# A change to a kernel

A Trainium2 kernel in raw Bass. Each change is traced through the code before it is run; then its result is given, and at the end why.

## The inputs

From the reference program:

~~~python
D_MODEL = 1024
BATCH = 1
SEQ = 256
DEPTH = 1
SSM_GROUP = 16
SSM_STATE = 64
SSM_WIDTH = D_MODEL // 2
SSM_GROUPS = SSM_WIDTH // SSM_GROUP
HEAD_DIM = 64
N_HEADS = D_MODEL // HEAD_DIM
N_KV = N_HEADS // 4
HPG = N_HEADS // N_KV
ATTN_WIDTH = N_HEADS * HEAD_DIM
KV_WIDTH = N_KV * HEAD_DIM
CMP_BLOCK = 32
CMP_STRIDE = 16
CMP_HIDDEN = 4 * HEAD_DIM
SLC_BLOCK = 64
SLC_TOPK = 16
WINDOW = 512
Q_CHUNK = 64
FORCED_SCORE = 1e4
IN_WIDTH = ATTN_WIDTH + 6 * KV_WIDTH + 3 * N_HEADS + SSM_WIDTH + 2 * D_MODEL
N_GROUPS = 4
EXP_PER_GROUP = 8
N_EXPERTS = N_GROUPS * EXP_PER_GROUP
TOPK_IN_GROUP = 2
D_EXPERT = D_MODEL // 4
MOE_BLOCK = 128
EPS = 1e-6
NEG = -1e30
GRID_W = 64
CTX_LEN = 256
NA_HEADS = 8
NA_WIN_R = 8
NA_WIN_C = 16
GQA_HEADS = 8
GQA_KV_HEADS = 2
Q_BLOCK = 128
ROPE_THETA = 10000.0
N_EXPERTS_2 = 32
TOP_K = 4
D_FF = D_MODEL
SWIGLU_LIMIT = 7.0
SWIGLU_ALPHA = 1.702
EXPERT_BLOCK = 128
NORM_EPS = 1e-6
NA_WIDTH = NA_HEADS * HEAD_DIM
IN_COLS = sum(IN_SPLITS)
def setup_inputs(seed=0):
    out = dict(first_inputs(seed))
    for name, value in second_inputs(seed + 1).items():
        if name != "x":
            out[name + "_2"] = value
    return out
def setup_inputs(seed=0):
    import zlib
    import numpy as np
    out = dict(_drawn_inputs(seed))
    spreads = {}
    factors = {'ada_b': 2.86,
     'norm1_g': 8.0,
     'ssm_lam_re': 8.0,
     'ssm_lam_im': 3.211,
     'ssm_log_dt': 3.302,
     'ssm_b_re': 4.525,
     'ssm_b_im': 6.224,
     'ssm_c_re': 5.281,
     'ssm_c_im': 4.282,
     'nsa_cmp_pos': 8.0,
     'norm2_g': 2.701,
     'moe_b_group': 8.0,
     'moe_b_expert': 7.041,
     'g_pre_mix_2': 2.766,
     'g_post_ffn_2': 4.008,
     'rpb_2': 4.691,
     'g_qnorm_2': 4.212,
     'g_knorm_2': 6.384,
     'b_router_2': 3.074,
     'b_gu_2': 8.0,
     'b_dn_2': 8.0}
    for name, (base, spread) in spreads.items():
        noise = np.random.default_rng([zlib.crc32(name.encode()), seed]).standard_normal(out[name].shape)
        drawn = base * np.exp(spread * noise) if base else spread * noise
        out[name] = __import__('jax').numpy.asarray(drawn.astype(out[name].dtype))
    for name, factor in factors.items():
        out[name] = (out[name] * factor).astype(out[name].dtype)
    return out
~~~

## The kernel

This version passes the check below. Parts that the changes do not touch are left out, as marked.

~~~python
from contextlib import ExitStack
import numpy as np
import concourse.bass as bass
from concourse import mybir
F32 = mybir.dt.float32
BF16 = mybir.dt.bfloat16
I32 = mybir.dt.int32
ALU = mybir.AluOpType
ACT = mybir.ActivationFunctionType
AX = mybir.AxisListType
P = 128
T = 256
D = 1024
KD = D // P
TT = T // P
# ... lines 16 to 19 left out
E = 32
GROUP = {1: 4, 2: 1}
SLOTS = {1: 32, 2: 64}
# ... lines 23 to 29 left out
def constants():
    p = np.arange(P)
    parts = {}
# ... lines 33 to 36 left out
    end = np.arange(NCMP) * 16 + 31
    parts["cmpmask"] = np.where(end[None, None, :] <= t[:, :, None], 0.0, NEG).reshape(P, -1)
    parts["cmprow"] = (t >= 31).astype(np.float64)
    parts["before"] = (p[:, None] < p[None, :]).astype(np.float64)
    mirror = np.zeros((P, P))
    mirror[p, (p // 64) * 64 + 63 - p % 64] = 1.0
    parts["mirror"] = mirror
    parts["time"] = np.broadcast_to(np.arange(T)[None, :], (P, T))
    col = 63 - p % 64
    c0 = np.clip(col - 8, 0, 48)
    kc = np.arange(64)
    parts["namask"] = np.where((kc[None, :] >= c0[:, None]) & (kc[None, :] < c0[:, None] + 16), 0.0, NEG)
    nf = 16
    freqs = 10000.0 ** (-np.arange(nf) / nf)
    row, cl = t // 64, t % 64
    angr, angc = row[:, :, None] * freqs, cl[:, :, None] * freqs
    parts["ropecos"] = np.concatenate([np.cos(angr), np.cos(angr), np.cos(angc), np.cos(angc)], -1).reshape(P, -1)
# ... lines 54 to 59 stand in the diff
        at += a.shape[1]
        cols.append(a)
    return np.ascontiguousarray(np.concatenate(cols, 1).astype(np.float32))
CONST_ARRAY = constants()
NCONST = CONST_ARRAY.shape[1]
class Counts:
    def __init__(self, known):
        self.known, self.names, self.values, self.n = known, {}, {}, {}
    def mark(self, sem, key):
        name = self.names[id(sem)]
        assert (name, key) not in self.values, (name, key)
        self.n[name] = self.values[name, key] = self.n.get(name, 0) + 1
        return 1
    def nth(self, sem, key):
        return 1 if self.known is None else self.known[self.names[id(sem)], key]
def program(nc, A, const, out, known):
    counts = Counts(known)
    mark, nth = counts.mark, counts.nth
    with ExitStack() as ctx:
# ... lines 79 to 87 left out
        def cst(name, a=None, b=None):
            at, n = CONST[name]
            return K[:, at + (a or 0):at + (n if b is None else b)]
# ... lines 91 to 93 left out
        hN = sb("hN", [P, TT, D])
# ... lines 95 to 107 left out
        arena = sb("arena", [P, ARENA])
        ps = ctx.enter_context(nc.psum_tensor("ps", [P, 8, 512], F32))
        def carve(at, *shape):
            n = int(np.prod(shape))
            assert at + n <= ARENA, (at, n)
            v = arena[:, at:at + n]
            if len(shape) == 2:
                v = v.rearrange("p (a b) -> p a b", b=shape[1])
            if len(shape) == 3:
                v = v.rearrange("p (a b c) -> p a b c", b=shape[1], c=shape[2])
            return v
# ... lines 119 to 186 left out
        qt2 = L3(TT, 512)
        kbN = L3(4, P)
# ... lines 189 to 196 stand in the diff
        ysF, ysM = M(512), M(512)
        xsM1 = biasB[:, 0:1024].rearrange("p (k s) -> p k s", s=P)
        ysF1, ysM1 = biasB[:, 1024:2048], biasB[:, 2048:3072]
        glu = M(512)
        lin = M(512)
# ... lines 202 to 209 stand in the diff
        sel = M(TT, E + 8)
        t1 = M(E * E)
        t2 = M(E * E)
        gx = M(TT, 8)
        m8 = M(TT, 8)
        rt = M(TT, 16)
        crow = M(4, E)
        tabI = sb("tabI", [1, 2, E], I32)
# ... lines 218 to 273 left out
        for i, (key, _, _) in enumerate(chunks):
# ... lines 275 to 292 left out
        biasb_in = sem("expert_biases_in")
        xin = sem("x_in")
        filled = signal("psum_filled")
        emptied = signal("psum_emptied")
        vemptied = signal("psum_emptied_by_vector")
        madeV = signal("made_by_vector")
# ... lines 299 to 319 left out
        def mm(*a, start, stop, **k):
            ins = nc.tensor.matmul(*a, start=start, stop=stop, **k)
            if pending[0] and start and not stop:
                ins.then_inc(freed, pending[0])
                pending[0] = 0
            return ins
# ... lines 326 to 351 left out
        for n, k in enumerate(("ssm_c_re", "ssm_c_im")):
            src = A[k].rearrange("g h p -> (g h) p").rearrange("(t q) p -> q t p", q=P)
            dst = cR[:, n, :].rearrange("p (t s c) -> p t s c", t=4, s=2)
# ... lines 355 to 367 left out
        def _(sp):
            sp.dma_start(K[:, :], const[:, :]).then_inc(xin, 16)
            sp.dma_start(hN[:, :, :], A["x"].rearrange("(a p) d -> p a d", p=P)).then_inc(xin, 16)
# ... lines 371 to 374 left out
            def load_moe1(group, wait):
                for j in range(3 * GROUP[1]):
# ... lines 377 to 379 left out
                    sp.dma_start(slot_ap(i, (KD, 256) if j < 8 else (2, D)), src).then_inc(full[i % RING], 16)
            s1, s2 = S[1, "first"], S[2, "first"]
            def free1(j, groups):
                sp.wait_ge((gates_used, s1["hidden"], s1["down"])[j // 4], groups)
# ... lines 384 to 395 left out
            def load_moe2(e, wait):
                for j in range(12):
# ... lines 398 to 402 left out
                    else:
                        src = A["w_dn_2"][bass.ds(e, 1), (j - 8) * 256:(j - 7) * 256, :].rearrange("e (k p) c -> p (e k) c", p=P)
                        sp.dma_start(slot_ap(i, (2, D)), src).then_inc(full[i % RING], 16)
            def free2(e, j):
                if j == 7:
                    sp.wait_ge(s2["hidden"], e)
# ... lines 409 to 416 left out
            for a in range(TT):
                sp.dma_start(out.rearrange("(a p) d -> p a d", p=P)[:, a, :], hN[:, a, :]).then_inc(out_sem, 16)
            sp.wait_ge(out_sem, 16 * TT)
        @block.gpsimd
        def _(g):
            for dst, src in smalls:
                g.dma_start(dst, src).then_inc(tables_in, 16)
            g.wait_ge(madeA, nth(madeA, "cols"))
            for kv in range(2):
                g.wait_ge(emptied, nth(emptied, ("p1", 6 + kv)))
# ... lines 427 to 434 left out
            g.dma_start(hN[:, :, :], A["ctx_2"].rearrange("(a p) d -> p a d", p=P)).then_inc(ctx_in, 16)
            for tt in range(TT):
                if tt == 1:
                    g.wait_ge(filled, nth(filled, ("S", 2, 3)))
                for h in range(8):
                    for r in range(2):
                        row = 2 * tt + r
# ... lines 442 to 450 stand in the diff
        def _(pe):
            ident = cst("ident")
            ones = cst("ones")
            def free_chunk(ins):
                ins.then_inc(freed, 1)
            def transpose(dst, src):
                return nc.tensor.transpose(dst, src, ident[0:src.shape[0], 0:src.shape[0]])
            pe.wait_ge(xin, 32)
            for tt in range(TT):
                for k in range(KD):
                    last = transpose(ps[:, 1 + tt * 2 + k // 4, (k % 4) * P:(k % 4 + 1) * P], hN[:, tt, k * P:(k + 1) * P])
# ... lines 462 to 473 left out
            def modulation(g, k):
                w = weights(pe, ("mod", g, k))
                if k == 0 and g >= 1:
                    pe.wait_ge(emptied, nth(emptied, ("mod rows", g - 1)))
# ... lines 478 to 485 left out
            def turn_modulation(g):
                pe.wait_ge(emptied, nth(emptied, ("mod rows", g)))
                if g >= 1:
                    pe.wait_ge(vemptied if g == 1 else emptied, nth(vemptied if g == 1 else emptied, ("mod columns", g - 1)))
# ... lines 490 to 507 left out
            def take_bank():
                b = turn[0] % 2
                g = turn[0]
                if g >= 2:
                    pe.wait_ge(emptied, nth(emptied, ("p1", g - 2)))
# ... lines 513 to 531 left out
            def ssm_in(j):
                if j >= 2:
                    pe.wait_ge(vemptied, nth(vemptied, ("bu", j - 2)))
                elif j == 0:
                    pe.wait_ge(emptied, nth(emptied, "cT"))
# ... lines 537 to 589 left out
            pe.wait_ge(emptied, nth(emptied, ("p1", turn[0] - 1)))
# ... lines 591 to 673 left out
            def values(n, i, u):
# ... lines 675 to 677 left out
                if n == 1:
                    g, tt, a = u
                    if a == "cmp" and i >= 3:
                        pe.wait_ge(emptied, nth(emptied, ("O", n, i - 1)))
# ... lines 682 to 690 left out
                    last.then_inc(filled, mark(filled, ("O", n, i)))
                else:
                    a, hp, tt = u
                    if i >= 2:
                        pe.wait_ge(emptied, nth(emptied, ("O", n, i - 2)))
# ... lines 696 to 701 left out
                    last.then_inc(filled, mark(filled, ("O", n, i)))
            gate_at = [0, None]
            def gate_products(n):
                for i in range(gate_at[0], gate_at[0] + n):
                    group, m, k = i // (2 * KD), i // KD % 2, i % KD
                    if i % (2 * KD) == 0:
                        gate_at[1] = weights(pe, (("mga", "mgs")[group % 2], group // 2))
                        if group >= 1:
                            pe.wait_ge(emptied, nth(emptied, ("gate", group - 1)))
# ... lines 711 to 731 left out
            pe.wait_ge(emptied, nth(emptied, ("mod columns", 5)))
# ... lines 733 to 740 left out
            pe.wait_ge(emptied, nth(emptied, ("O", 1, len(units1) - 1)))
# ... lines 742 to 773 left out
            def moe_front(n, wr, nr, rbias):
# ... lines 775 to 785 left out
                last.then_inc(filled, mark(filled, "hN" + key))
                pe.wait_ge(madeV, nth(madeV, "chosen" + key))
                for tt in range(TT):
                    mm(ps[:, 5, 128 + tt * E:128 + (tt + 1) * E], cst("before"), Am[:, tt, :], start=True, stop=tt == 0)
                    if tt == 1:
                        last = mm(ps[:, 5, 128 + E:128 + 2 * E], ones, Am[:, 0, :], start=False, stop=True)
                for tt in range(TT):
                    last = mm(ps[0:1, 5, 256:256 + E], ones[:, 0:1], Am[:, tt, :], start=tt == 0, stop=tt == 1)
# ... lines 794 to 800 stand in the diff
                    for tt in range(TT):
                        last = mm(ps[:, 2 * (k // 4), (k % 4) * P:(k % 4 + 1) * P], hN[:, tt, k * P:(k + 1) * P], onehot[:, tt, :],
                                  start=tt == 0, stop=tt == 1)
                last.then_inc(s["gathered"], 1)
# ... lines 805 to 812 stand in the diff
                    last = transpose(ps[:, bank, at + tt * P:at + (tt + 1) * P], onehot[:, tt, :])
                last.then_inc(s["spreadT"], 1)
            def scatter_group(s, ys, onehotT):
                for k in range(KD):
                    last = mm(ps[:, 4 + k // 2, (k % 2) * T:(k % 2 + 1) * T], ys[:, k * P:(k + 1) * P], onehotT,
                              start=False, stop=False, skip_group_check=True)
                last.then_inc(s["scattered"], 1)
            def scatter(s, ys, onehotT):
                for c in (0, 4, 1, 5, 2, 6, 3, 7):
                    r = 64 * (c // 4)
                    last = mm(ps[:, 4 + c // 2, (c % 2) * T:(c % 2 + 1) * T], ys[r:r + 64, (c % 4) * P:(c % 4 + 1) * P],
                              onehotT[r:r + 64, :], start=False, stop=False, skip_group_check=True)
                last.then_inc(s["scattered"], 1)
# ... lines 826 to 829 left out
            def group_tile(it, u, j, shape):
                i = moe1_at + 3 * GROUP[1] * u + j
                pe.wait_ge(full[i % RING], it * 32 + 16 * (i // RING + 1))
                return slot_ap(i, shape)
            def hidden_group(it, u, s, xs, first):
                for n in range(2):
                    w = [group_tile(it, u, 4 * n + x, (KD, 256)) for x in range(4)]
                    for k in range(KD):
                        for x in range(4):
                            last = mm(ps[32 * x:32 * x + 32, 1, n * 256:(n + 1) * 256], xs[:, k, x * 32:(x + 1) * 32],
# ... lines 840 to 842 left out
                last.then_inc(s["hidden"], 1)
            def down_group(it, u, s):
                w = [group_tile(it, u, 8 + x, (2, D)) for x in range(4)]
                for half in range(2):
                    for f in range(2):
                        for x in range(4):
                            last = mm(ps[32 * x:32 * x + 32, 3 * half, :], actT[:, f, x * 32:(x + 1) * 32],
                                      w[x][:, f, half * 512:(half + 1) * 512], start=f == 0, stop=f == 1)
                last.then_inc(s["down"], 1)
            def rows2(e, j):
                i = moe2_at + j
                pe.wait_ge(full[i % RING], e * 16 + 16 * (i // RING + 1))
                return slot_ap(i, (2, D))
# ... lines 856 to 862 stand in the diff
                    for n in range(2):
                        for r in range(2):
                            last = mm(ps[64 * r:64 * r + 64, 1 + n, :], xs[:, k, :], w[:, n, r * 512:(r + 1) * 512],
                                      start=False, stop=k == KD - 1)
                    if k == KD - 1:
                        last.then_inc(s["hidden"], 1)
                    elif first:
# ... lines 870 to 876 stand in the diff
                        last = mm(ps[64 * r:64 * r + 64, 3, :], actT[:, f % 4, (f // 4) * 64:(f // 4 + 1) * 64],
                                  w[:, f % 2, r * 512:(r + 1) * 512], start=False, stop=f == 7)
# ... lines 879 to 881 left out
            def moe1():
                s, x = S[1, "first"], S[1, "more"]
                def further(it, u, p, q, b):
                    pe.wait_ge(s["ys"], p + 1)
                    pe.wait_ge(x["gather_onehot"], q + 1)
                    gather_group(x, ohgM)
                    pe.wait_ge(x["xs"], q + 1)
                    hidden_group(it, u, x, xsM1, False)
                    pe.wait_ge(x["spread_onehot"], q + 1)
# ... lines 891 to 896 left out
                    pe.wait_ge(x["ys"], q + 1)
                    scatter_group(x, ysM1, ohtM)
                def first(it, u, p):
                    hidden_group(it, u, s, xsP, True)
                    pe.wait_ge(s["gather_onehot"], p + 2)
                    pe.wait_ge(s["ys"], p + 1)
                    gather_group(s, ohgF)
                    pe.wait_ge(s["spread_onehot"], p + 1)
# ... lines 905 to 910 left out
                    pe.wait_ge(s["xs"], p + 2)
                    down_group(it, u, s)
                def begin(it, u, p):
                    pe.wait_ge(s["xs"], p + 1)
                    pe.wait_ge(s["spread"], p + 1)
                pe.wait_ge(s["gather_onehot"], 1)
                gather_group(s, ohgF)
                run_experts(pe, 1, further, first, begin)
                pe.wait_ge(s["ys"], E // GROUP[1] + 1)
                pe.wait_ge(s["spread"], E // GROUP[1] + 1)
                scatter_group(s, ysF1, ohtF[1])
            def moe2():
                s, x = S[2, "first"], S[2, "more"]
                def further(it, u, e, q, b):
                    pe.wait_ge(s["ys"], e + 1)
                    pe.wait_ge(x["gather_onehot"], q + 1)
                    gather(x, ohgM[:, :, 0:SLOTS[2]])
                    pe.wait_ge(x["xs"], q + 1)
                    hidden2(e, u, x, xsM, False)
                    pe.wait_ge(x["act"], q + 1)
                    act_turn(2, x)
                    pe.wait_ge(x["spread_onehot"], q + 1)
                    spread_turn(x, ohsM, 1, 0)
                    pe.wait_ge(x["actT"], q + 1)
                    down2(e, u, x, False)
                    pe.wait_ge(x["ys"], q + 1)
# ... lines 937 to 958 stand in the diff
                scatter(s, ysF, ohtF[1])
            moe_front(1, wr1, 36, rb[0:1, 0:36])
# ... lines 961 to 966 left out
            for tt in range(TT):
                for k in range(KD):
                    last = transpose(ps[:, 1 + tt * 2 + k // 4, (k % 4) * P:(k % 4 + 1) * P], hN[:, tt, k * P:(k + 1) * P])
# ... lines 970 to 977 left out
            def bank2():
                g = turn2[0]
                if g >= 4:
                    pe.wait_ge(emptied, nth(emptied, ("p2", g - 4)))
# ... lines 982 to 1026 left out
            pe.wait_ge(emptied, nth(emptied, "kbT"))
            pe.wait_ge(emptied, nth(emptied, ("p2", turn2[0] - 1)))
            pe.wait_ge(madeV, nth(madeV, ("bias", 0)))
            attention(2, units2)
            pe.wait_ge(emptied, nth(emptied, ("O", 2, len(units2) - 1)))
# ... lines 1032 to 1051 left out
            for c in range(4):
# ... lines 1053 to 1057 left out
                        last = mm(ps[:, 4 + c, m * T:(m + 1) * T], w[:, k, m * P:(m + 1) * P], mgd[:, k, :],
                                  start=k == 0, stop=k == KD - 1)
                last.then_inc(filled, mark(filled, ("y2", c)))
# ... lines 1061 to 1067 stand in the diff
            sumsq("postf", 0, hT[:, :, T:2 * T])
            pe.wait_ge(madeV, nth(madeV, "xout"))
            for tt in range(TT):
# ... lines 1071 to 1074 left out
        def _(act_):
            a = nc.scalar.activation
            for dst, src in vectors:
                act_.dma_start(dst, src).then_inc(small_in, 16)
            def copy(dst, src, scale=1.0):
                return a(dst, src, ACT.Copy, scale=scale)
            def sqrt(key, dst):
                act_.wait_ge(madeV, nth(madeV, ("var", key)))
                a(dst, dst, ACT.Sqrt).then_inc(madeA, mark(madeA, ("std", key)))
# ... lines 1084 to 1107 left out
            def mod_rows(g):
                act_.wait_ge(filled, nth(filled, ("mod rows", g)))
                copy(mod_row.rearrange("p a b -> p (a b)"), ps[:, 3, :]).then_inc(emptied, mark(emptied, ("mod rows", g)))
            def mod_columns(g):
# ... lines 1112 to 1118 left out
                last.then_inc(emptied, mark(emptied, ("mod columns", g)))
# ... lines 1120 to 1133 left out
            def ssm_matrices():
# ... lines 1135 to 1137 left out
                last.then_inc(emptied, mark(emptied, "bbT"))
# ... lines 1139 to 1141 left out
                last.then_inc(emptied, mark(emptied, "cT"))
            turn = [0]
            nsin = [0]
            def take(fn):
                g = turn[0]
                act_.wait_ge(filled, nth(filled, ("p1", g)))
                fn(ps[:, g % 2, :]).then_inc(emptied, mark(emptied, ("p1", g)))
# ... lines 1149 to 1162 left out
            for i, (n, c, _) in enumerate(IN1):
                if n in ("u", "q"):
                    dst = (uT if n == "u" else qT)[:, 2 * c:2 * c + 2, :]
                    take(lambda b: copy(dst, two(b), 0.125 if n == "q" else 1.0))
                elif n in ("kslc", "kwin"):
                    dst = kslc if n == "kslc" else kwin
# ... lines 1169 to 1238 left out
            def outs(n, i, u):
                if n == 1:
# ... lines 1241 to 1243 left out
                    act_.wait_ge(filled, nth(filled, ("O", n, i)))
                    last = copy(oT[:, 2 * g:2 * g + 2, tt * P:(tt + 1) * P], ps[:, 6, 0:2 * P].rearrange("p (a b) -> p a b", a=2))
                else:
                    x, hp, tt = u
                    act_.wait_ge(filled, nth(filled, ("O", n, i)))
                    last = copy(o2[:, (0 if x == "na" else 4) + hp, tt * P:(tt + 1) * P], ps[:, 6 + i % 2, 0:P])
                last.then_inc(emptied, mark(emptied, ("O", n, i)))
            gate_at = [0]
            def gate_products(n):
                for i in range(gate_at[0], gate_at[0] + n):
                    if i % (2 * KD) == 2 * KD - 1:
# ... lines 1255 to 1257 left out
                        dst = mgd[:, 2 * c:2 * c + 2, :] if x == 0 else hT[:, 2 * c:2 * c + 2, T:2 * T]
                        copy(dst, ps[:, 7, :].rearrange("p (m t) -> p m t", t=T)).then_inc(emptied, mark(emptied, ("gate", group)))
# ... lines 1260 to 1279 left out
            def moe_front(key, do_square=True):
# ... lines 1281 to 1284 left out
                act_.wait_ge(filled, nth(filled, "hN" + key))
                for tt in range(TT):
                    for q in range(2):
                        if key == "f1":
                            last = copy(hN[:, tt, :].rearrange("t (k p) -> t k p", p=P)[:, :, q * 64:(q + 1) * 64],
                                        ps[:, 1 + tt * 2 + q, :].rearrange("t (p k) -> t k p", k=KD))
                        else:
                            last = copy(hN[:, tt, q * 512:(q + 1) * 512], ps[:, 1 + tt * 2 + q, :])
                last.then_inc(madeA, mark(madeA, "hN" + key))
                act_.wait_ge(madeV, nth(madeV, "shifted" + key))
                last = a(Wt[:, :, 0:E], lg[:, :, 0:E], ACT.Exp)
                if key == "f1":
                    last = a(rt[:, :, 0:4], gx[:, :, 0:4], ACT.Exp)
                last.then_inc(madeA, mark(madeA, "exp" + key))
                act_.wait_ge(madeV, nth(madeV, "ready" + key))
# ... lines 1300 to 1314 stand in the diff
                last = a(sgl[:, m, :, :].rearrange("p a b -> p (a b)"), ps[:, m, :], ACT.Sigmoid)
            last.then_inc(madeA, mark(madeA, "ysig"))
# ... lines 1317 to 1335 left out
            def take2(fn):
                g = turn2[0]
                act_.wait_ge(filled, nth(filled, ("p2", g)))
                fn(ps[:, g % 4, :]).then_inc(emptied, mark(emptied, ("p2", g)))
# ... lines 1340 to 1362 left out
            copy(kbT[0:64, 1, :], ps[0:64, 7, :]).then_inc(emptied, mark(emptied, "kbT"))
# ... lines 1364 to 1386 left out
        def _(v):
            V = nc.vector
            tt_, ts, stt = V.tensor_tensor, V.tensor_scalar, V.scalar_tensor_tensor
# ... lines 1390 to 1393 left out
            def rms(key, bank, dst, n=D):
                v.wait_ge(filled, nth(filled, ("ss", key)))
                ts(dst, ps[:, bank, 0:T], 1.0 / n, EPS, ALU.mult, ALU.add).then_inc(madeV, mark(madeV, ("var", key)))
# ... lines 1397 to 1409 left out
            V.tensor_copy(ident16, cst("ident"))
# ... lines 1411 to 1413 left out
            V.tensor_copy(packs[32:48, 2, :].rearrange("p (s c) -> p s c", s=2),
                                     dt2[32:48, :, None].broadcast_to([16, 2, 64])).then_inc(madeV, mark(madeV, "dt rows"))
# ... lines 1416 to 1424 left out
            def step(ins):
                v.drain()
# ... lines 1427 to 1431 left out
            tt_(sm(3), sm(2), sm(3), ALU.subtract).then_inc(madeV, mark(madeV, "angle"))
# ... lines 1433 to 1478 left out
            def fraction(j):
# ... lines 1480 to 1484 left out
                stt(f, cst("time"), th, f, ALU.mult, ALU.subtract).then_inc(madeV, mark(madeV, ("fr", j)))
# ... lines 1486 to 1523 left out
            def maxima(n, i, u):
# ... lines 1525 to 1528 left out
                dst = stat[:, i % 2, 0:ns].rearrange("p (a s) -> p a s", a=2)
                V.tensor_reduce(dst, sc[:, :, :, 0:m], AX.X, ALU.max, negate=True).then_inc(madeV, mark(madeV, ("mx", n, i)))
# ... lines 1531 to 1546 left out
            def bias(tt):
                v.wait_ge(bias_in[tt], 256)
                x = nab2[:, :, :].rearrange("p h (r c) -> p (h r) c", c=64)
                tt_(x, x, over(cst("namask"), 32), ALU.add).then_inc(madeV, mark(madeV, ("bias", tt)))
# ... lines 1551 to 1561 left out
            v.wait_ge(emptied, nth(emptied, ("p1", 12)))
# ... lines 1563 to 1594 left out
            def top(scores, n, kth, chosen, a1, a2):
# ... lines 1596 to 1605 left out
                step(ts(chosen, chosen, kth - 0.5, None, ALU.is_lt))
            def top_experts(scores, kth, chosen, tt):
                best, gt, eq, cum = m8[:, tt, :], t1[:, 0:E], t1[:, E:2 * E], t1[:, 2 * E:3 * E]
# ... lines 1609 to 1611 left out
                ts(gt, scores, t_, None, ALU.is_gt)
                step(ts(eq, scores, t_, None, ALU.is_equal))
                V.tensor_reduce(left, gt, AX.X, ALU.add)
                step(V.tensor_tensor_scan(cum, cst("ones", 0, E), eq, 0.0, ALU.mult, ALU.add))
                step(ts(left, left, -1.0, kth + 0.5, ALU.mult, ALU.add))
                step(stt(eq, cum, left, eq, ALU.is_lt, ALU.mult))
                step(tt_(chosen, gt, eq, ALU.add))
# ... lines 1619 to 1631 stand in the diff
                step(last)
                if key == "f1":
                    step(V.tensor_copy(gx[:, :, 0:4], lg[:, :, 0:4]))
# ... lines 1635 to 1637 left out
                    for tt in range(TT):
                        e4 = t1[:, 0:E].rearrange("p (g e) -> p g e", e=8)
                        step(ts(gx[:, tt, 4:8], gx[:, tt, 4:8], -1.0, -NEG, ALU.add, ALU.mult))
                        step(tt_(e4, lg[:, tt, 4:36].rearrange("p (g e) -> p g e", e=8), B(gx[:, tt, 4:8], 8), ALU.add))
                        step(V.tensor_copy(lg[:, tt, 0:E], t1[:, 0:E]))
                        step(ts(gx[:, tt, 0:4], gx[:, tt, 0:4], rt[:, tt, 8:9], None, ALU.subtract))
                for tt in range(TT):
                    top_experts(lg[:, tt, 0:E], 2 if key == "f1" else 4, Am[:, tt, :], tt)
                V.memset(crow[:, 3, 1:2], 0.0).then_inc(madeV, mark(madeV, "chosen" + key))
                step(V.tensor_reduce(rt[:, :, 9], lg[:, :, 0:E], AX.X, ALU.max))
# ... lines 1648 to 1667 left out
                step(ts(sel[:, :, :], sel[:, :, :], -1.0, None, ALU.add))
                v.wait_ge(madeA, nth(madeA, "exp" + key))
                step(tt_(Wt[:, :, 0:E], Wt[:, :, 0:E], Am[:, :, :], ALU.mult))
                step(V.tensor_reduce(rt[:, :, 10], Wt[:, :, 0:E], AX.X, ALU.add))
# ... lines 1672 to 1675 left out
                for tt in range(TT):
                    last = ts(Wt[:, tt, 0:E], Wt[:, tt, 0:E], rt[:, tt, 10:11], None, ALU.mult)
# ... lines 1678 to 1680 left out
            def moe(n):
                s, x = S[n, "first"], S[n, "more"]
                w = 512 if n == 2 else 256
                def of_slots(slots):
# ... lines 1685 to 1696 stand in the diff
                        d4 = dst.rearrange("p a (x s) -> p a x s", s=SLOTS[1])
                        step(tt_(d4, of_slots(slots), of_group(sel, g), ALU.is_equal))
                        last = tt_(d4, d4, of_group(Wt, g), ALU.mult)
                    else:
                        for tt in range(TT):
                            for x in range(2):
                                e = bass.ds(g, 1)
                                last = ts(dst[:, tt, x * SLOTS[2]:(x + 1) * SLOTS[2]], slots, sel[:, tt, e], Wt[:, tt, e],
# ... lines 1705 to 1711 stand in the diff
                    last.then_inc(s["xs"], 1)
                def ys_out(s, dst, dst1):
                    if n == 1:
                        V.tensor_copy(dst1[:, 0:512], ps[:, 0, :])
                        V.tensor_copy(dst1[:, 512:1024], ps[:, 3, :]).then_inc(s["ys"], 1)
# ... lines 1717 to 1723 stand in the diff
                        V.tensor_copy(glu[:, 0:w], ps[:, 1, 0:w]).then_inc(s["glu"], 1)
                        v.drain()
                        tt_(lin[:, 0:w], ps[:, 1, w:2 * w], glu[:, 0:w], ALU.mult)
                    else:
                        ts(glu, ps[:, 1, :], 7.0, None, ALU.min).then_inc(s["glu"], 1)
                        ts(lin, ps[:, 2, :], 7.0, -7.0, ALU.min, ALU.max)
# ... lines 1730 to 1734 left out
                slots0 = cst("time", 0, SLOTS[n])
                def further(it, u, e, q, b):
                    slots = cst("time")[:, bass.ds(b * SLOTS[n], SLOTS[n])]
                    gather_onehot(x, ohgM, e, slots)
                    spread_onehot(x, ohsM, e, slots)
                    v.wait_ge(x["gathered"], q + 1)
                    pair_out(x, xsM1) if n == 1 else xs_out(x, xsM)
                    units(x, q + 1)
                    v.wait_ge(x["down"], q + 1)
# ... lines 1744 to 1767 stand in the diff
            v.wait_ge(filled, nth(filled, "moe1"))
            for k in range(KD):
# ... lines 1770 to 1783 left out
            v.wait_ge(emptied, nth(emptied, ("p2", 3)))
# ... lines 1785 to 1789 left out
            ts(rn[:, 0:24], rn[:, 0:24], 1.0 / HD, EPS, ALU.mult, ALU.add).then_inc(madeV, mark(madeV, ("var", "heads")))
# ... lines 1791 to 1797 left out
            for x, x1, x2, nh in ((qbN, qt1, qt2, 8), (kbN, kt1, qt2, 2)):
                for tt in range(TT):
                    h3 = lambda y: y[:, tt, 0:nh * HD].rearrange("p (h d) -> p h d", d=HD)
                    h5 = lambda y: y[:, tt, 0:nh * HD].rearrange("p (h a b c) -> p h a b c", a=2, b=2, c=16)
                    tt_(h3(x1), h3(x), over(cst("ropecos", tt * HD, (tt + 1) * HD), nh), ALU.mult)
                    sn = cst("ropesin", tt * HD, (tt + 1) * HD).rearrange("p (a b c) -> p a b c", a=2, b=2)
                    for b in range(2):
                        tt_(h5(x2)[:, :, :, b, :], h5(x)[:, :, :, 1 - b, :],
                            sn[:, None, :, b, :].broadcast_to([P, nh, 2, 16]), ALU.mult)
                    v.drain()
                    step(tt_(h3(x), h3(x1), h3(x2), ALU.add))
            V.tensor_copy(kt1[:, :, 0:HD], kbN[:, :, HD:2 * HD])
# ... lines 1810 to 1815 stand in the diff
                for k in range(KD):
                    last = stt(xT[:, k, :], o2[:, k, :], g_[:, k:k + 1], xT[:, k, :], ALU.mult, ALU.add)
                last.then_inc(madeV, mark(madeV, out_key))
            residual("post", gain[:, 4, :], "xf2")
            moe_front("f2", gain[:, 5, :], mod2[:, 24:32, 0], 32)
# ... lines 1821 to 1823 left out
_SQUEEZE = ["ada_w", "ada_b", "norm1_g", "w_in", "ssm_lam_re", "ssm_lam_im", "ssm_log_dt", "ssm_b_re", "ssm_b_im",
# ... lines 1825 to 1828 left out
            "w_o_2", "w_router_2", "b_router_2", "w_gu_2", "b_gu_2", "w_dn_2", "b_dn_2"]
# ... lines 1830 to 1845 left out
        A = {name: nc.dram_tensor(f"in_{name}_dram", shape, F32, kind="ExternalInput").ap()
             for name, shape in shapes.items()}
# ... lines 1848 to 1852 left out
~~~

## The check

Each version is built for the chip and then run in the instruction-level simulator with its race detector on. The run must end, and the outputs must be finite and agree with the reference within bounds. A version can fail by a data race, a semaphore race, a deadlock, NaN or inf, wrong values, a read of memory that it has not written, or a refusal by the build. The simulator fills memory that was never written with NaN and refuses most reads of bytes that still belong to an earlier tile. The race detector takes semaphore waits and drains, with what follows from them, as order. Queue order serves between TensorE's matmuls and transposes, except in the row-tile case below; on another engine it does not order a compute instruction's write after an earlier compute instruction's read, whatever the distance. It also counts as data races, when nothing orders them, two engines on one PSUM bank and 32-partition quadrant, reads included; two matmuls from different row tiles of one tiling mode into one bank and quadrant; and two Pool instructions in which different Q7 cores both read or both write the same 16 partitions, the cores being counted from each operand's start partition. A wait on an engine's compute instruction covers its earlier compute instructions. Most reads of SBUF or PSUM bytes last written under another tensor's name are refused, padding included.

## Change 1, to the kernel above

~~~diff
--- before.py
+++ after.py
@@ -54,6 +54,7 @@
     parts["ropesin"] = np.concatenate([-np.sin(angr), np.sin(angr), -np.sin(angc), np.sin(angc)], -1).reshape(P, -1)
     parts["parity"] = ((p[:, None] // 16) % 2 == (p[None, :] // 64)).astype(np.float64)
     parts["half"] = (p[:, None] // 64 == np.arange(2)[None, :]).astype(np.float64)
+    parts["third"] = (p[:, None] % 32 == np.arange(E + 1)[None, :]).astype(np.float64)
     at, cols = 0, []
     for name, a in parts.items():
         CONST[name] = (at, a.shape[1])
@@ -189,8 +190,9 @@
         kt1 = L3(4, P)
         M = Lay()
         biasB = M(3072)
+        bias16 = biasB[:, 0:1536].bitcast(BF16)
+        bias32 = carve(4608, 3072)
         xsP, xsM = M(KD, P), M(KD, SLOTS[2])
-        xsF = xsP.rearrange("p a b -> p (a b)")[:, 0:KD * SLOTS[2]].rearrange("p (k s) -> p k s", s=SLOTS[2])
         ohgF, ohgM = M(TT, P), M(TT, P)
         ohsF, ohsM = M(TT, P), M(TT, P)
         ohtF, ohtM = [M(T), M(T)], M(T)
@@ -202,8 +204,8 @@
         sg = M(512)
         act = M(512)
         actT = M(4, P)
-        esel = [M(SLOTS[2]), M(SLOTS[2])]
-        zero = M(512)
+        esel16 = [M(SLOTS[2] // 2).bitcast(BF16), M(SLOTS[2] // 2).bitcast(BF16)]
+        zero16 = M(256).bitcast(BF16)
         lg = M(TT, 36)
         Am = M(TT, E)
         Wt = M(TT, E + 4)
@@ -442,9 +444,10 @@
                         src = bass.AP(tensor=A["rpb_2"].tensor, offset=h * 465 + (7 - row) * 31 + 15 - 63,
                                       ap=[[1, 64], [31, 4], [1, 64]])
                         g.dma_start(nab2[64 * r:64 * r + 64, h, :].rearrange("p (a b) -> p a b", b=64), src).then_inc(bias_in[tt], 16)
-            g.wait_ge(madeV, nth(madeV, "biasB"))
-            g.dma_start(biasB[0:E, 0:2048], A["b_gu_2"]).then_inc(biasb_in, 16)
-            g.dma_start(biasB[0:E, 2048:3072], A["b_dn_2"]).then_inc(biasb_in, 16)
+            g.wait_ge(emptied, nth(emptied, ("O", 2, 15)))
+            for r in range(0, 96, 32):
+                g.dma_start(bias32[r:r + E, 0:2048], A["b_gu_2"]).then_inc(biasb_in, 16)
+                g.dma_start(bias32[r:r + E, 2048:3072], A["b_dn_2"]).then_inc(biasb_in, 16)
         units1 = [(g, tt, a) for g in range(4) for tt in range(TT) for a in ("cmp", "slc", "win")]
         units2 = [(a, hp, tt) for tt in range(TT) for a in ("na", "gqa") for hp in range(4)]
         @block.tensor
@@ -794,7 +797,7 @@
                 last.then_inc(filled, mark(filled, "places" + key))
                 pe.wait_ge(madeV, nth(madeV, "tables" + key))
                 for b in range(4):
-                    last = mm(ps[:, 4 + b, :], zero[:, 0:P], zero, start=True, stop=True)
+                    last = mm(ps[:, 4 + b, :], zero16[:, 0:P], zero16, start=True, stop=True)
                 last.then_inc(filled, mark(filled, "zeroed" + key))
             def gather_group(s, onehot):
                 for k in range(KD):
@@ -805,8 +808,14 @@
             def gather(s, xs_onehot):
                 for k in range(KD):
                     for tt in range(TT):
-                        last = mm(ps[:, 0, k * SLOTS[2]:(k + 1) * SLOTS[2]], hN[:, tt, k * P:(k + 1) * P], xs_onehot[:, tt, :],
+                        last = mm(ps[:, 3, k * SLOTS[2]:(k + 1) * SLOTS[2]], hN[:, tt, k * P:(k + 1) * P], xs_onehot[:, tt, :],
                                   start=tt == 0, stop=tt == 1)
+                last.then_inc(s["gathered"], 1)
+            def gather_half(s, onehot, half):
+                for k in range(4):
+                    for tt in range(TT):
+                        d = (4 * half + k) * P
+                        last = mm(ps[:, 0, k * P:(k + 1) * P], hN[:, tt, d:d + P], onehot[:, tt, :], start=tt == 0, stop=tt == 1)
                 last.then_inc(s["gathered"], 1)
             def spread_turn(s, onehot, bank, at):
                 for tt in range(TT):
@@ -856,7 +865,7 @@
             def hidden2(e, u, s, xs, first):
                 for n in range(2):
                     for r in range(2):
-                        mm(ps[64 * r:64 * r + 64, 1 + n, :], esel[u], biasB[:, n * D + r * 512:n * D + (r + 1) * 512],
+                        mm(ps[64 * r:64 * r + 64, 1 + n, :], esel16[u][0:96], bias16[0:96, n * D + r * 512:n * D + (r + 1) * 512],
                            start=True, stop=False)
                 for k in range(KD):
                     w = rows2(e, k)
@@ -870,7 +879,7 @@
                         last.then_inc(used2, 1)
             def down2(e, u, s, first):
                 for r in range(2):
-                    mm(ps[64 * r:64 * r + 64, 3, :], esel[u], biasB[:, 2048 + r * 512:2048 + (r + 1) * 512], start=True, stop=False)
+                    mm(ps[64 * r:64 * r + 64, 3, :], esel16[u][0:96], bias16[0:96, 2048 + r * 512:2048 + (r + 1) * 512], start=True, stop=False)
                 for f in range(8):
                     w = rows2(e, 8 + f // 2)
                     for r in range(2):
@@ -937,22 +946,29 @@
                     pe.wait_ge(x["spread"], q + 1)
                     scatter(x, ysM, ohtM)
                 def first(it, u, e):
-                    hidden2(e, u, s, xsF, True)
-                    pe.wait_ge(s["gather_onehot"], e + 2)
-                    gather(s, ohgF[:, :, 0:SLOTS[2]])
+                    hidden2(e, u, s, xsP[:, :, u * SLOTS[2]:(u + 1) * SLOTS[2]], True)
+                    if u == 0:
+                        pe.wait_ge(s["gather_onehot"], it + 2)
+                        gather_half(s, ohgF, 0)
+                    pe.wait_ge(s["ys"], e + 1)
+                    scatter(s, ysF, ohtF[(u + 1) % 2])
+                    if u == 1:
+                        pe.wait_ge(s["xs"], it * 2 + 3)
+                        gather_half(s, ohgF, 1)
                     pe.wait_ge(s["act"], e + 1)
-                    pe.wait_ge(s["ys"], e + 1)
                     act_turn(2, s)
                     pe.wait_ge(s["spread_onehot"], e + 1)
                     spread_turn(s, ohsF, 1, 0)
-                    scatter(s, ysF, ohtF[(u + 1) % 2])
                     pe.wait_ge(s["actT"], e + 1)
                     down2(e, u, s, True)
                 def begin(it, u, e):
-                    pe.wait_ge(s["xs"], e + 1)
+                    pe.wait_ge(s["xs"], it * 2 + 2)
                     pe.wait_ge(s["spread"], e + 1)
                 pe.wait_ge(s["gather_onehot"], 1)
-                gather(s, ohgF[:, :, 0:SLOTS[2]])
+                for half in range(2):
+                    if half == 1:
+                        pe.wait_ge(s["xs"], 1)
+                    gather_half(s, ohgF, half)
                 run_experts(pe, 2, further, first, begin)
                 pe.wait_ge(s["ys"], E + 1)
                 pe.wait_ge(s["spread"], E + 1)
@@ -1061,7 +1077,7 @@
                 freeing()
             sumsq("post", 0, hT[:, :, T:2 * T])
             moe_front(2, wr2, 32, rb[0:1, 36:68])
-            pe.wait_ge(biasb_in, 32)
+            pe.wait_ge(madeV, nth(madeV, "bias16"))
             moe2()
             last = mm(ps[:, 0, 0:1], ones, csil[:, 0:1], start=True, stop=True)
             last.then_inc(filled, mark(filled, "moe2"))
@@ -1300,15 +1316,27 @@
             def moe(n):
                 s, x = S[n, "first"], S[n, "more"]
                 w = 512 if n == 2 else 256
-                def block_of(s, q, onehotT):
+                def half_out(s, half):
+                    copy(xsP[:, 4 * half:4 * half + 4, :].rearrange("p a b -> p (a b)"), ps[:, 0, :]).then_inc(s["xs"], 1)
+                def block_of(s, q, onehotT, second=None):
+                    if second is not None:
+                        act_.wait_ge(s["hidden"], q)
+                        half_out(s, 0)
                     act_.wait_ge(s["glu"], q)
                     a(sg[:, 0:w], glu[:, 0:w], ACT.Sigmoid, scale=1.702 if n == 2 else 1.0).then_inc(s["sig"], 1)
                     act_.wait_ge(s["turned"], q)
                     copy(actT.rearrange("p a b -> p (a b)")[:, 0:w], ps[:, 3, 0:w]).then_inc(s["actT"], 1)
+                    if second is not None:
+                        act_.wait_ge(s["gathered"], second * 2 + 4)
+                        half_out(s, 1)
                     act_.wait_ge(s["spreadT"], q)
                     copy(onehotT, ps[:, 3, T:2 * T] if n == 1 else ps[:, 1, 0:T]).then_inc(s["spread"], 1)
+                if n == 2:
+                    for half in range(2):
+                        act_.wait_ge(s["gathered"], half + 1)
+                        half_out(s, half)
                 run_experts(act_, n, lambda it, u, e, q, b: block_of(x, q + 1, ohtM),
-                            lambda it, u, e: block_of(s, e + 1, ohtF[u % 2]))
+                            lambda it, u, e: block_of(s, e + 1, ohtF[u % 2], it if n == 2 and u == 1 else None))
             attention(1, units1)
             act_.wait_ge(filled, nth(filled, "z"))
             for m in range(2):
@@ -1619,13 +1647,11 @@
             def moe_front(key, gs, sh, nr):
                 rms(key, 0, rstd[:, 0:T])
                 modulate(hT[:, :, 0:T], xT[:, :, :], rstd[:, 0:T], gs, sh, "h" + key)
-                V.memset(zero, 0.0)
+                V.memset(zero16, 0.0)
                 V.memset(sel[:, :, E:E + 8], 0.0)
                 V.memset(Wt[:, :, E:E + 4], 0.0)
                 V.memset(ohtF[1], 0.0)
                 V.memset(ysF1 if key == "f1" else ysF, 0.0)
-                if key == "f2":
-                    V.memset(biasB, 0.0).then_inc(madeV, mark(madeV, "biasB"))
                 v.wait_ge(filled, nth(filled, "logits" + key))
                 for tt in range(TT):
                     last = V.tensor_copy(lg[:, tt, 0:nr], ps[:, 5, tt * 64:tt * 64 + nr])
@@ -1685,12 +1711,13 @@
                     return slots[:, None, None, :].broadcast_to([P, TT, 4, SLOTS[1]])
                 def of_group(table, g):
                     return table[:, :, bass.ds(g * 4, 4)][:, :, :, None].broadcast_to([P, TT, 4, SLOTS[1]])
-                def gather_onehot(s, dst, g, slots):
+                def gather_onehot(s, dst, g, slots, pair=1):
                     if n == 1:
                         last = tt_(dst.rearrange("p a (x s) -> p a x s", s=SLOTS[1]), of_slots(slots), of_group(sel, g), ALU.is_equal)
                     else:
-                        for tt in range(TT):
-                            last = ts(dst[:, tt, 0:SLOTS[2]], slots, sel[:, tt, bass.ds(g, 1)], None, ALU.is_equal)
+                        for x in range(pair):
+                            for tt in range(TT):
+                                last = ts(dst[:, tt, x * SLOTS[2]:(x + 1) * SLOTS[2]], slots, sel[:, tt, bass.ds(g + x, 1)], None, ALU.is_equal)
                     last.then_inc(s["gather_onehot"], 1)
                 def spread_onehot(s, dst, g, slots):
                     if n == 1:
@@ -1705,7 +1732,7 @@
                                           ALU.is_equal, ALU.mult)
                     last.then_inc(s["spread_onehot"], 1)
                 def xs_out(s, dst):
-                    V.tensor_copy(dst.rearrange("p a b -> p (a b)"), ps[:, 0, :]).then_inc(s["xs"], 1)
+                    V.tensor_copy(dst.rearrange("p a b -> p (a b)"), ps[:, 3, :]).then_inc(s["xs"], 1)
                 def pair_out(s, dst):
                     for x in range(2):
                         last = V.tensor_copy(dst[:, 4 * x:4 * x + 4, :].rearrange("p a b -> p (a b)"), ps[:, 2 * x, :])
@@ -1717,7 +1744,7 @@
                     else:
                         V.tensor_copy(dst, ps[:, 3, :]).then_inc(s["ys"], 1)
                 def select(dst, e):
-                    V.tensor_copy(dst, cst("ident")[:, bass.ds(e, 1)].broadcast_to([P, SLOTS[2]]))
+                    V.tensor_copy(dst[0:96], cst("third")[0:96, bass.ds(e, 1)].broadcast_to([96, SLOTS[2]]))
                 def units(s, q):
                     v.wait_ge(s["hidden"], q)
                     if n == 1:
@@ -1744,24 +1771,32 @@
                     ys_out(x, ysM, ysM1)
                 def first(it, u, e):
                     units(s, e + 1)
-                    if n == 2:
-                        select(esel[(u + 1) % 2], e + 1)
-                    v.wait_ge(s["gathered"], e + 2)
-                    pair_out(s, xsP) if n == 1 else xs_out(s, xsF)
-                    gather_onehot(s, ohgF, e + 2, slots0)
+                    if n == 1:
+                        v.wait_ge(s["gathered"], e + 2)
+                        pair_out(s, xsP)
+                        gather_onehot(s, ohgF, e + 2, slots0)
+                    else:
+                        select(esel16[(u + 1) % 2], e + 1)
                     v.wait_ge(s["spreadT"], e + 1)
                     spread_onehot(s, ohsF, e + 1, slots0)
+                    if n == 2 and u == 1:
+                        v.wait_ge(s["gathered"], it * 2 + 4)
+                        gather_onehot(s, ohgF, it * 2 + 4, slots0, 2)
                     v.wait_ge(s["down"], e + 1)
                     ys_out(s, ysF, ysF1)
                 V.memset(rt[:, :, 13:14], 0.0).then_inc(s["ys"], 1)
                 V.memset(crow[:, 3, 0:1], 0.0).then_inc(s["spread"], 1)
                 if n == 2:
-                    select(esel[0], 0)
-                gather_onehot(s, ohgF, 0, slots0)
+                    select(esel16[0], 0)
+                gather_onehot(s, ohgF, 0, slots0, 1 if n == 1 else 2)
                 spread_onehot(s, ohsF, 0, slots0)
                 v.wait_ge(s["gathered"], 1)
-                pair_out(s, xsP) if n == 1 else xs_out(s, xsF)
-                gather_onehot(s, ohgF, 1, slots0)
+                if n == 1:
+                    pair_out(s, xsP)
+                    gather_onehot(s, ohgF, 1, slots0)
+                else:
+                    v.wait_ge(s["gathered"], 2)
+                    gather_onehot(s, ohgF, 2, slots0, 2)
                 run_experts(v, n, further, first)
             moe_front("f1", gain[:, 1, :], mod1[:, 24:32], 36)
             moe(1)
@@ -1810,6 +1845,13 @@
             V.tensor_copy(kt1[:, :, HD:2 * HD], kbN[:, :, 0:HD]).then_inc(madeV, mark(madeV, "rope"))
             attention(2, units2)
             merge("branch2", "gates2", "mgd2")
+            v.wait_ge(biasb_in, 96)
+            step(V.tensor_copy(bias16[0:96], bias32[0:96]))
+            for r in (64, 32):
+                step(tt_(bias32[0:r], bias32[0:r], bias16[0:r], ALU.subtract))
+                last = V.tensor_copy(bias16[0:r], bias32[0:r])
+                step(last)
+            last.then_inc(madeV, mark(madeV, "bias16"))
             def residual(key, g_, out_key):
                 rms(key, 0, rstd[:, 0:T])
                 step(tt_(o2[:, :, :], o2[:, :, :], over(rstd[:, 0:T], KD), ALU.mult))
~~~

### Trace

1. The diff, hunk by hunk.
- `third`: new constant, [128, 33], `p % 32 == column`.
- `bias16` is `biasB[:, 0:1536]` as 3072 BF16; `bias32 = carve(4608, 3072)` is arena columns 4608 to 7679; `xsF` goes.
- `esel16` (two of 64 BF16 columns) and `zero16` (512 BF16 columns) replace the F32 ones.
- Pool: six bias DMAs into `bias32`, waiting on `("O", 2, 15)`; `biasb_in` reaches 96.
- `mm` for zeroing takes `zero16`.
- `gather` moves to bank 3; new `gather_half` writes bank 0.
- `hidden2` and `down2`: bias products with K = 96 in BF16.
- TensorE `first`/`begin`/start for layer 2: pairwise gather, scatter moved earlier, new `xs` counts.
- `moe2` now waits on `madeV` "bias16".
- ScalarE: `half_out` copies bank 0 to `xsP` and increments `s["xs"]`.
- VectorE: memset of `biasB` goes; `gather_onehot` gets `pair`; `xs_out` reads bank 3; `select` reads `third`; `first` no longer increments `s["xs"]` in layer 2; the bias split is added after `merge`.

2. Is every selector column legal? `select(esel16[(u + 1) % 2], e + 1)` reaches e + 1 = 32 at the last expert. `third` has columns 0 to 32, and column 32 is all zero since `p % 32` is at most 31. This closes.

3. Is the bias split arithmetic right? `bias16[0:96]` first gets the rounded value hi in all three copies. For r = 64, `bias32[0:64]` becomes b - hi and `bias16[0:64]` its rounding mid. For r = 32, `bias32[0:32]` becomes b - hi - mid and `bias16[0:32]` its rounding. Partitions 64 to 95 hold hi, 32 to 63 mid, 0 to 31 lo. `third[0:96, e]` is one at e, 32 + e and 64 + e, so the product sums all three. Each step is followed by a drain, through `step`. Both inputs of the subtract start at partition 0. Values close.

4. Who writes the bias operands first? The six DMAs add 6 x 16 = 96, and `v.wait_ge(biasb_in, 96)` is the full total, so partial DMA counts cannot satisfy it. TensorE waits on "bias16". Only partitions 0 to 95 of `bias16` and `esel16` are read, and those are written; the lost memset is not missed. Whether arena columns 4608 to 7679, or the first 1536 columns of the M layout, still hold live branch data at that time depends on layout lines left out.

5. Are the new matmul operands legal? Out partitions 64r to 64r+63 match 64 stationary columns; 512 F32 columns fill one bank; both operands are BF16; K starts at partition 0 as the weight products do. `zero16[:, 0:P]` is [128, 128] and `zero16` [128, 512]. `gather_half` writes four pieces of 128 columns, 512 in all. Nothing fails here.

6. Counts of `gathered`, `xs` and `gather_onehot` for layer 2.
- Start: VectorE `gather_onehot(…, 0, …, 2)` gives 1. TensorE gathers half 0 (`gathered` 1), ScalarE copies (`xs` 1), TensorE waits `xs` 1, gathers half 1 (2), ScalarE copies (`xs` 2). VectorE waits `gathered` 2 and writes the one-hots of experts 2 and 3 (`gather_onehot` 2).
- it = 0, u = 0: `begin` waits `xs` 2. After `hidden2`, TensorE waits `gather_onehot` 2 and gathers half 0 (`gathered` 3).
- u = 1: `begin` waits `xs` 2 again. ScalarE waits `hidden` 2, which covers the earlier gather, and copies half 0 (`xs` 3). TensorE waits it*2+3 = 3 and gathers half 1 (4). ScalarE waits 0*2+4 = 4 and copies (`xs` 4). VectorE waits 4 and writes experts 4 and 5 (`gather_onehot` 3).
- it = 7: `begin` 16, `gather_onehot` 9, `xs` 17, `gathered` 18: consistent.
- it = 15: one-hots for experts 34 and 35; `sel` has E + 8 = 40 columns. In bounds.

7. Can this cycle? At u = 1 TensorE issues `hidden2`, waits for `ys` e+1 from VectorE's previous expert, then `xs` it*2+3, which ScalarE gives after `hidden` alone. ScalarE then waits `glu`, which VectorE gives after `hidden`. `turned` follows `act`, and `gathered` was issued before `act_turn`. `spreadT` follows. No loop of waits among the printed lines.

8. `xsP` and bank 0: does `half_out(s, 0)` overwrite `xsP` while `hidden2` of u = 1 reads it? It waits `act_.wait_ge(s["hidden"], q)` with q = e + 1, the end of that read. Does `gather_half` at u = 0 overwrite bank 0 while ScalarE still reads? `pe.wait_ge(s["xs"], it * 2 + 2)` covers that copy. Bank 3 in `further` follows `pe.wait_ge(s["ys"], e + 1)`, so VectorE's last read is over. These close.

9. The producer of `s["xs"]` changed from VectorE to ScalarE. What did the old wait cover besides the copy? The old VectorE order in `first` was `units`, `select(esel[(u + 1) % 2], e + 1)`, then `xs_out(s, xsF)` incrementing `xs`. TensorE's `pe.wait_ge(s["xs"], e + 1)` in `begin` therefore also ordered the selector write before `hidden2` read `esel[u]`. Which wait does so now?

10. Follow expert 0 to expert 1. VectorE in `first(0)`: `units(s, 1)` (waits `hidden` 1, increments `glu`; the line with `act` is left out, but it belongs to `units`, which is called first), then `select(esel16[1], 1)`, then the wait on `spreadT` 1, then `spread_onehot` raising its count to 2, and `ys_out` raising `ys` to 2.
TensorE after `hidden2` of expert 0 waits: `gather_onehot` 2 (VectorE's start), `ys` 1 (start), `act` 1 (before the select), `spread_onehot` 1 (start), `actT` 1 (ScalarE), weight DMAs. Then `begin` for expert 1 waits `xs` 2 and `spread` 2, both ScalarE. `hidden2(1, 1, …)` reads `esel16[1][0:96]` in its first instruction. The first VectorE increments after that select are `spread_onehot` 2 and `ys` 2, and TensorE waits for both only after `hidden2`.

11. Could ScalarE carry the order? Its waits in block 1 are `glu` 1, `turned` 1, `spreadT` 1: one VectorE instruction before the select, and two TensorE ones. `half_out` waits only `hidden` and `gathered`. None follows the select. `further` does wait `ys` e+1, yet it runs only for an expert with overflow blocks. SP's printed waits for the layer-2 weights are on `hidden`, not on a later VectorE instruction. `run_experts` is left out; its printed callbacks supply the sync, and the passing code had the `xs` wait there.

12. The same gap recurs for each later expert, for example it = 7, u = 0: `select(esel16[1], 15)` against `hidden2` of expert 15, which has waited only `xs` 16 and `spread` 16. The first selector, `select(esel16[0], 0)`, is covered by `pe.wait_ge(s["gather_onehot"], 1)`. The reverse direction is safe, since VectorE waits `hidden` e+1, behind `down2` of expert e-1. The Trainium skill's architecture page says engines run in parallel and synchronize only through semaphores, so the long TensorE work in between is timing and not order.

13. Ranking. Values, counts and bank handovers hold in the printed lines. What remains is a write of `esel16` on VectorE and a read on TensorE with no wait between them, from the first layer-2 pair on, independent of the data for any expert without `further`. In time the copy very likely lands early, so wrong values are unlikely, but a detector that takes only waits and drains as order should report the pair. The arena placement of `bias32` and `bias16` is a lesser unknown, and would also tend to show as a race. Forecast: a data race on the selector tile.

Verdict before the run: it fails with a data race (chance of passing: 8 in 100).

### Result

The version failed with a data race.

~~~text
RaceCondition: Single-core race (core 0)
READ(arena) without proper synchronization with prior op WRITE(arena) which is DVE instruction #881, but this READ is only synchronized with DVE instructions through #880.
Prior Instruction I-7088 : DVE TensorCopy out=[dt.bfloat16@arena_set+19968:[[32200, 96], [1, 64]]] in=[dt.float32@consts_set:R[DVE_tmp_7093][[1411, 96], [0, 64]]] 
Current Instruction I-3980 :  PE Matmult out=[dt.float32@ps_set+512:[[4096, 64], [1, 512]]] in=[dt.bfloat16@arena_set:[[32200, 96], [1, 512]], dt.bfloat16@arena_set+19968:[[32200, 96], [1, 64]]] start_tensor_calc=True stop_tensor_calc=False tile_size=(128, 64) tile_position=(0, 0) 
~~~

## Trying a fix

Steps 9 to 12 found it. DVE #881, I-7088, is the `select` just after `units`, which ends at #880. PE Matmult I-3980 is the bias product into bank 1. Offset 19968 is `esel16[0]` (9984 F32 columns), so it was caught at an even expert; expert 1 likely escaped through `further`'s `ys` wait.

~~~diff
--- before.py
+++ after.py
@@ -1771,4 +1771,6 @@
                     ys_out(x, ysM, ysM1)
                 def first(it, u, e):
+                    if n == 2:
+                        select(esel16[(u + 1) % 2], e + 1)
                     units(s, e + 1)
                     if n == 1:
@@ -1776,6 +1778,4 @@
                         pair_out(s, xsP)
                         gather_onehot(s, ohgF, e + 2, slots0)
-                    else:
-                        select(esel16[(u + 1) % 2], e + 1)
                     v.wait_ge(s["spreadT"], e + 1)
                     spread_onehot(s, ohsF, e + 1, slots0)
~~~

With `select` ahead of `units`, the `glu` and `act` increments follow it, and TensorE waits `act` e + 1 before the next expert's `hidden2`. The new risk is overwriting a selector still in use: that buffer was last read by expert e - 1, whose `down2` VectorE has awaited through `down` e in the previous `ys_out` step, and `further` of expert e reads the other buffer. No count changes. A later fault hidden so far, in the overflow path or the values, remains possible. Chance of passing: 87 in 100.

The patched version passed the check.

The run confirms that the `select` ahead of `units` closes the reported pair in the check; the patched version was not run on a chip. This cures the fault and gives up no part of the change, though `glu` and `act` now come behind the selector write. That `act` is raised inside `units`, and that #880 ends it, rests on left-out lines. Inside `units`, before the `act` increment, would serve too.

## Why change 1 failed

The rule is that of the Trainium skill's architecture page: engines order each other only through semaphores, and by the check's text a wait on an engine's compute instruction covers its earlier compute instructions. Before the change, VectorE's own `xs` increment came after the select, so the wait in `begin` covered both. A chip has the same unordered read of the selector, though the spread, `actT` and `down2` work between likely hides it (not run).

The trace in hindsight. The forecast was right. Step 9 decided it by asking what the old `xs` wait covered besides the copy, and step 10 showed the missing order on experts 0 and 1; the message names that kind of pair, on the other selector tile. The counts in steps 6, 10 and 12 recount correctly, among them 16, 9, 17 and 18 at it = 7. Step 4 left the placement of `bias32` and `bias16` open on unseen layout lines; the patched version passes, which settles it for the check. Step 11 rested on the unseen `run_experts` and partly unseen weight waits; the message confirms that no order came from there for the reported pair. Step 13's "very likely lands early" is a guess about timing, not run.

To carry over. When a change moves a semaphore's increment to another engine, list everything the old producer had issued before that increment, such as a selector write, and find for each reader a wait that still follows it.
